# A change to a kernel

A Trainium2 kernel in raw Bass. Each change is traced through the code before it is run; then its result is given, and at the end why.

## The inputs

From the reference program:

~~~python
D_MODEL = 1024
BATCH = 1
SEQ = 256
DEPTH = 2
NORM_EPS = 1e-6
ROPE_THETA = 500000.0
A_HEADS = 4
A_HEAD_DIM = 64
A_WIDTH = A_HEADS * A_HEAD_DIM
A_DECAY_LORA = 64
A_ICLR_LORA = 64
A_GATE_LORA = 160
A_GN_EPS = 64e-5
A_SIZES = (A_WIDTH, A_WIDTH, A_WIDTH, A_DECAY_LORA, A_ICLR_LORA, A_GATE_LORA)
A_PROJ = sum(A_SIZES)
B_HEADS = 4
B_HEAD_DIM = 64
B_WIDTH = B_HEADS * B_HEAD_DIM
B_ROT_DIM = B_HEAD_DIM // 4
B_PATTERNS = ((128, 1), (512, 4), (2048, 16))
B_BLOCK = 128
B_PROJ = 3 * B_WIDTH
C_HEADS = 4
C_NOPE_DIM = 128
C_ROPE_DIM = 64
C_V_DIM = 128
C_Q_LORA = 256
C_KV_LORA = 128
C_WIDTH = C_HEADS * C_V_DIM
C_Q_BLOCK = 128
C_PROJ = C_Q_LORA + C_KV_LORA + C_ROPE_DIM
MIX_WIDTH = A_WIDTH + B_WIDTH + C_WIDTH
P_TOTAL = A_PROJ + B_PROJ + C_PROJ
D_FF = ((8 * D_MODEL + 767) // 768) * 256
HEAD_DIM = 64
MEM_HEADS = 4
MEM_WIDTH = MEM_HEADS * HEAD_DIM
SB_HEADS = (D_MODEL - MEM_WIDTH) // (2 * HEAD_DIM)
MOBA_HEADS = SB_HEADS
SB_WIDTH = SB_HEADS * HEAD_DIM
def setup_inputs(seed=0):
    out = dict(first_inputs(seed))
    for name, value in second_inputs(seed + 1).items():
        if name != "x":
            out[name + "_2"] = value
    return out
def setup_inputs(seed=0):
    import zlib
    import numpy as np
    out = dict(_drawn_inputs(seed))
    spreads = {}
    factors = {'attn_norm_g': 2.669,
     'a_decay_up': 5.286,
     'a_k_k': 7.391,
     'a_k_a': 5.259,
     'a_ln_w': 6.452,
     'a_ln_b': 5.55,
     'c_q_norm_g': 8.0,
     'c_kv_norm_g': 8.0,
     'final_norm_g': 2.668,
     'norm_g_2': 5.115,
     'mem_norm_g_2': 8.0,
     'final_norm_g_2': 2.797}
    for name, (base, spread) in spreads.items():
        noise = np.random.default_rng([zlib.crc32(name.encode()), seed]).standard_normal(out[name].shape)
        drawn = base * np.exp(spread * noise) if base else spread * noise
        out[name] = __import__('jax').numpy.asarray(drawn.astype(out[name].dtype))
    for name, factor in factors.items():
        out[name] = (out[name] * factor).astype(out[name].dtype)
    return out
~~~

## The kernel

This version passes the check below. Parts that the changes do not touch are left out, as marked.

~~~python
import math
from contextlib import ExitStack
import numpy as np
import concourse.bass as bass
from concourse import mybir
fp32 = mybir.dt.float32
f32r = mybir.dt.float32r
i32 = mybir.dt.int32
ALU = mybir.AluOpType
ACT = mybir.ActivationFunctionType
AX = mybir.AxisListType
T, D, DEPTH, P = 256, 1024, 2, 128
NT = T // P
# ... lines 14 to 20 left out
CL = 64
NJ = T // CL
# ... lines 23 to 44 left out
    at = 0
# ... lines 46 to 51 left out
_columns("first", [("within", 512), ("maskg", 128), ("lev", 5 * 64), ("nlev0", 64), ("nlev0t", 64), ("ident64", 64), ("center", 128),
                   ("rotc", 128), ("dup", 128), ("dil", 384)])
_columns("second", [("sbneg", 384), ("sbbias", 384), ("trisb", 128), ("cos2", 256), ("sin2", 256)])
def constants():
    c = {array: np.zeros((P, w), np.float32) for array, w in WIDTH.items()}
    def put(name, a):
        array, at, w = CONSTS[name]
        c[array][:, at:at + w] = np.asarray(a, np.float32).reshape(P, w)
    p = np.arange(P)
    row, col = p[:, None], p[None, :]
    same = (row // CL) == (col // CL)
# ... lines 63 to 65 left out
    key, query = row % CL, np.arange(CL)[None, :]
# ... lines 67 to 69 left out
    put("nlev0", np.where(level(key, query, 1), -1.0, 0.0))
    put("nlev0t", np.where(level(query, key, 1), -1.0, 0.0))
    put("ident64", key == query)
    put("center", (row == col) - same / CL)
    put("within", np.broadcast_to(np.arange(512)[None, :] % CL > 0, (P, 512)))
# ... lines 75 to 101 left out
    ch = p % HD
# ... lines 103 to 110 left out
class Chain:
    def __init__(self, K, eng, own):
        self.K, self.eng, self.own = K, eng, own
    def post(self, ins, name=None):
        ins.then_inc(*self.K.up(name or self.own))
# ... lines 116 to 118 left out
    def __call__(self, ins, name=None):
        self.post(ins, name)
        self.sync(name)
class Stream:
    PIECES = 2
    def __init__(self, K):
        self.K, self.nc = K, K.nc
# ... lines 126 to 137 left out
        self.first = 0
    def piece(self, ap, p):
        return ap[:, p * self.width:(p + 1) * self.width]
    def has(self, i):
        return self.first + i < len(self.src)
    def load_piece(self, sp, i, p):
        g = self.first + i
        sp.dma_start(self.piece(self.raw[g % self.RAW], p), self.piece(self.src[g], p)).then_inc(
            self.K.sem(f"first_piece{p}"), 16)
    def load(self, sp, i):
        g = self.first + i
# ... lines 149 to 154 left out
    def split_hi(self, act, i, p):
        g = self.first + i
# ... lines 157 to 163 left out
        self.nc.scalar.activation(hi, self.piece(self.raw[g % self.RAW], p), ACT.Copy).then_inc(self.hi_ready, 1)
    def split_lo(self, dve, i, p):
        g = self.first + i
# ... lines 167 to 170 left out
    def arrived(self, pe, i, p):
        pe.wait_ge(self.lo_ready, self.PIECES * (self.first + i) + p + 1)
    def used(self, eng, i):
        eng.wait_ge(self.chunk_used, self.first + i)
    def slot(self, i):
        return self.split[(self.first + i) % self.SPL]
def two(ap):
    return ap.rearrange("p (j t) -> p j t", j=2)
class Kernel:
    def __init__(self, nc, ctx, io):
        self.nc, self.ctx, self.io = nc, ctx, io
        self.sems, self.total, self.base, self.named = {}, {}, {}, {}
        self.X = self.sb("x_res", [P, KT, T])
        self.HI = self.sb("act_hi", [P, KT, T], f32r)
        self.LO = self.sb("act_lo", [P, KT, T], f32r)
        self.PRMS = self.sb("prm", [P, WIDTH["prm"] + N_PRMS])
        self.st = Stream(self)
        self.SQ = self.sb("squares", [P, 3, 512])
        self.RSALL = self.sb("norm_rs", [P, T + NT])
        self.RSB, self.RS = self.RSALL[:, 0:T], self.RSALL[:, T:T + NT]
        self.cst_sb = {"both": self.sb("consts_both", [P, WIDTH["both"]]), "prm": self.PRMS}
        self.banks = [ctx.enter_context(nc.psum_tensor(f"bank{i}", [P, 512], fp32)) for i in range(8)]
    def sb(self, name, shape, dt=fp32, c=None):
        self.named[name] = self.named.get(name, -1) + 1
        name = f"{name}_{self.named[name]}" if c else name
        return (c or self.ctx).enter_context(self.nc.sbuf_tensor(name, shape, dt))
    def sem(self, name):
        if name not in self.sems:
            self.sems[name] = self.ctx.enter_context(self.nc.semaphore(name))
        return self.sems[name]
    def begin(self, chunks_before):
        self.base = dict(self.total)
        self.st.first += chunks_before
    def up(self, name, n=1):
        self.total[name] = self.total.get(name, 0) + n
        return self.sem(name), n
    def at(self, name, n):
        return self.sem(name), self.base.get(name, 0) + n
    def cst(self, name):
        array, at, w = CONSTS[name]
        return self.cst_sb[array][:, at:at + w]
    def prm(self, at, n=1):
        return self.PRMS[:, WIDTH["prm"] + at:WIDTH["prm"] + at + n]
class Norm:
    def __init__(self, K, n, chunk, gain):
        self.K, self.nc, self.n, self.chunk, self.gain = K, K.nc, n, chunk, gain
# ... lines 217 to 228 left out
    def x_add(self, dve, p, bank):
        x = self.K.X[:, 2 * p:2 * p + 2, :]
        self.wait_out(dve, p)
        self.nc.vector.tensor_tensor(x, x, two(bank[:, :]), ALU.add).then_inc(self.K.sem("x_new"), 1)
# ... lines 233 to 260 left out
    def spread(self, pe, bank):
        pe.wait_ge(self.K.sem("square_sum"), 4 * self.n + 4)
        total, ones = self.K.SQ[:, 2, 0:T], self.K.cst("ones")
        for t in range(NT):
            self.nc.tensor.matmul(bank[:, T + t:T + t + 1], total[:, t * P:(t + 1) * P], ones[:, 0:1], start=True, stop=True)
        self.nc.tensor.matmul(bank[:, 0:T], ones, total, start=True, stop=True).then_inc(self.K.sem("rms_sum"), 1)
    def root(self, act, bank):
        act.wait_ge(self.K.sem("rms_sum"), self.n + 1)
        self.nc.scalar.activation(self.K.RSALL[:, :], bank[:, 0:T + NT], ACT.Sqrt, scale=1.0 / D,
# ... lines 270 to 276 left out
class FoldedNorm(Norm):
# ... lines 278 to 302 left out
    def scaled_spread(self, pe, bank):
        pe.wait_ge(self.K.sem("scaled_sum"), 4)
        total, ones = self.SQ2[:, 2, 0:T], self.K.cst("ones")
        for t in range(NT):
            self.nc.tensor.matmul(bank[:, T + t:T + t + 1], total[:, t * P:(t + 1) * P], ones[:, 0:1], start=True, stop=True)
        self.nc.tensor.matmul(bank[:, 0:T], ones, total, start=True, stop=True).then_inc(self.K.sem("scaled_rms_sum"), 1)
# ... lines 309 to 312 left out
    def scaled_mean(self, dve, bank):
        RS, step = self.K.RSALL, self.K.sem("scaled_mean")
        dve.wait_ge(self.K.sem("scaled_rms_sum"), 1)
        self.nc.vector.tensor_tensor(RS[:, :], bank[:, 0:T + NT], self.R1[:, :], ALU.mult).then_inc(step, 1)
# ... lines 317 to 333 left out
class Attention:
    def __init__(self, K, c, tag, groups, bank):
        self.K, self.groups = K, groups
        self.banks = K.banks[bank:bank + 4]
# ... lines 338 to 344 left out
    def scores(self, g, kt, score, ts=range(NT)):
        for t in ts:
            n = kt[t]
            for x in range(self.groups[g]):
                bank = self.banks[(2 if t == 0 else 0) + x % 2]
                ins = score(bank[:, (x // 2) * n:(x // 2 + 1) * n], x, t, n)
            ins.then_inc(*self.K.up("scores"))
    def softmax_max(self, dve, ch, g, kt, scale, bias, ts=range(NT)):
        V, nh = self.K.nc.vector, self.groups[g]
        for t in ts:
# ... lines 355 to 357 left out
            for b in range(2):
                src = self.banks[(2 if t == 0 else 0) + b][:, 0:i * n].rearrange("p (i n) -> p i n", i=i)
                dst = self.PRS[g][:, t, b:nh:2, 0:n]
                if bias is None:
                    ch.post(V.tensor_scalar(dst, src, by, None, ALU.mult))
                else:
                    row = bias[t].rearrange("p (i n) -> p i n", i=1).to_broadcast([P, i, n])
                    ch.post(V.scalar_tensor_tensor(dst, src, by, row, ALU.mult, ALU.add))
# ... lines 366 to 376 left out
    def softmax_div(self, dve, ch, g, kt, ts=range(NT)):
        V, nh = self.K.nc.vector, self.groups[g]
# ... lines 379 to 398 left out
    def copy_T(self, act, g, kt):
        w = kt[0] + kt[1]
        for x in range(self.groups[g]):
            act.wait_ge(*self.K.at("probs_T", self.before(g) + x + 1))
            self.K.nc.scalar.activation(self.PRT[:, x, 0:w], self.banks[x][:, 0:w],
                                        ACT.Copy).then_inc(*self.K.up("probs_T_sb"))
# ... lines 405 to 413 left out
def stage_start(K, block, norm, gains, first):
    nc, io, sem, st, up, at = K.nc, K.io, K.sem, K.st, K.up, K.at
    V, S = nc.vector, nc.scalar
    @block.sync
    def _(sp):
# ... lines 419 to 427 left out
        sp.dma_start(first["positions"], io["positions"]).then_inc(sem("pos_in"), 16)
# ... lines 429 to 444 left out
        ch = Chain(K, dve, "dve_step")
# ... lines 446 to 455 left out
def stage_mix1(K, block, c, layer, norm, after, first):
    nc, io, sem, cst, banks, st, up, at = K.nc, K.io, K.sem, K.cst, K.banks, K.st, K.up, K.at
    V, S, TE, G = nc.vector, nc.scalar, nc.tensor, nc.gpsimd
    HI, LO, RT = K.HI, K.LO, first["rope_tables"]
    N = N_MIX1
    SML = first["small_w"]
# ... lines 462 to 465 left out
    MHI, MLO = first["mixed_hi"], first["mixed_lo"]
# ... lines 467 to 475 left out
    chunks = lambda ap: ap.rearrange("p (u c) -> p u c", c=CL)
# ... lines 477 to 482 left out
    AD, RD = two(flat(9)), two(flat(10))
    KD, BD, BON = two(flat(11)), two(flat(12)), two(flat(3))
    VT, KTT, BTT = (flat(x).rearrange("p (u c) -> p u c", c=CL) for x in (0, 5, 6))
    RHS = RW[:, 7:9, :].rearrange("p a (u e c) -> p (a u) e c", e=2, c=CL)
    WU = K.sb("solved", [P, 8, 2, CL], c=c)
    MTS = RW[:, 15, 0:256].rearrange("p (j i c) -> p j i c", j=2, i=2)
    RP = flat(13).rearrange("p (i j c) -> p i j c", i=2, j=NJ)
    ST = RW[:, 14, 0:384].rearrange("p (j i c) -> p j i c", j=3, i=2)
    YQ, YA, YC = flat(2), flat(1), two(flat(12))
    att.PRS[1] = RW[:, 5:9, :].rearrange("p t (x n) -> p t x n", x=2).rearrange("p (t y) x n -> p t (y x) n", t=NT)
# ... lines 493 to 498 stand in the diff
    pos, ang, turns, r = (XY[:, t, e, :, :].rearrange("p u c -> p (u c)") for t in range(NT) for e in range(2))
    SINS = TI.rearrange("p (e u) c -> p e (u c)", e=2)
    CN = att.PRT[:, 0:2, :].rearrange("p a (b t) -> p (a b) t", b=2)[:, 0:3, :]
    CQN = PJ[:, T_K:T_K + 4, :]
    CKN = PJ[:, T_BQ:T_BQ + 4, :]
    CQR = PJ[:, T_CQ:T_CQ + 2, :]
# ... lines 505 to 507 left out
    RSQ = K.sb("lat_rs", [P, NT], c=c)
    R1, R2 = K.sb("rope_a", [P, 2, T], c=c), K.sb("rope_b", [P, 2, T], c=c)
    RSB2 = K.RSB.rearrange("p (j t) -> p j t", j=1).to_broadcast([P, 2, T])
    prm = lambda q, i=0, n=1: K.prm(layer * N_PRM + q + i, n)
# ... lines 512 to 517 stand in the diff
    c2 = float(np.float32(int((2 * math.pi - c1) * 2 ** 21) / 2 ** 21))
    c3 = 2 * math.pi - c1 - c2
    magic = 1.5 * 2.0 ** 23
    pi = float(np.nextafter(np.float32(math.pi), np.float32(0)))
    def rope_turns(dve, ch):
# ... lines 523 to 527 left out
    def rope_angles(dve, ch):
        for part in (c1, c2, c3):
            ch(V.scalar_tensor_tensor(ang[:, :], turns[:, :], -part, ang[:, :], ALU.mult, ALU.add))
        ch.post(V.tensor_scalar(SINS[:, 1, :], ang[:, :], pi, -pi, ALU.min, ALU.max), "angles")
        ch(V.tensor_scalar(turns[:, :], ang[:, :], math.pi / 2, -2 * math.pi, ALU.is_gt, ALU.mult))
        ch(V.scalar_tensor_tensor(r[:, :], ang[:, :], math.pi / 2, turns[:, :], ALU.add, ALU.add))
        ch.post(V.tensor_scalar(SINS[:, 0, :], r[:, :], pi, -pi, ALU.min, ALU.max), "angles")
    def rope_sines(act):
        act.wait_ge(*at("angles", 2))
        for half in range(2):
            w = slice(64 * half, 64 * half + 64)
# ... lines 539 to 545 left out
    def rope(src, rot, f, dst, ch, name):
        ch.post(V.tensor_tensor(R1[:, :, :], src, RT[:, 2 * f:2 * f + 1, :].to_broadcast([P, 2, T]), ALU.mult))
        ch(V.tensor_tensor(R2[:, :, :], two(rot), RT[:, 2 * f + 1:2 * f + 2, :].to_broadcast([P, 2, T]), ALU.mult))
        ch(V.tensor_tensor(dst, R1[:, :, :], R2[:, :, :], ALU.add), name)
    def rope_one(src, rot, f, dst, ch, name):
        ch.post(V.tensor_tensor(R1[:, 0, :], src, RT[:, 2 * f, :], ALU.mult))
# ... lines 552 to 557 left out
    def mix_shift(act, q):
        act.wait_ge(*at("projected", q + 1))
# ... lines 560 to 605 left out
    def tokens_pe(pe, n):
        if n == 0:
            pe.wait_ge(*at("kr_ready", 3))
            pe.wait_ge(*at("projected", 4))
        else:
            pe.wait_ge(*at("b_ready", 1))
            pe.wait_ge(*at("projected", 6))
        src, bank = ((KD, 7), (BD, 5))[n]
        for t in range(NT):
            for i in range(2):
                last = TE.transpose(by_unit(banks[bank], t, i),
                                    src[:, i, t * P:(t + 1) * P], cst("ident"))
        last.then_inc(*up("tokens_T"))
    def grams_pe(pe, t):
# ... lines 620 to 626 left out
        for i in range(2):
            for kb, src in enumerate((KD, BD)):
                for hb in range(2):
                    for jj in range(2):
                        at_, tok = (2 * i + kb) * P, slice(i * T + (2 * t + jj) * CL, i * T + (2 * t + jj + 1) * CL)
                        last = TE.matmul(banks[2 * t + hb][part(jj), at_:at_ + P],
                                         src[part(hb), i, (2 * t + jj) * CL:(2 * t + jj + 1) * CL],
                                         AR[part(hb), :, tok], start=True, stop=True)
        last.then_inc(*up("grams"))
    def a_tokens_pe(pe):
        pe.wait_ge(*at("tokens", 1))
        for t in range(NT):
            for i in range(2):
                last = TE.transpose(by_unit(banks[4], t, i),
                                    AD[:, i, t * P:(t + 1) * P], cst("ident"))
        last.then_inc(*up("tokens_T"))
    def gram_t_pe(pe):
        pe.wait_ge(*at("grams_sb", 2))
        for t in range(NT):
            for i in range(2):
# ... lines 647 to 655 stand in the diff
        for u in range(8):
            for jj in range(2):
                last = TE.matmul(banks[5][part(jj), u * CL:(u + 1) * CL], GM[part(jj), u, 0, :], VT[part(jj), u, :],
                                 start=True, stop=True)
# ... lines 660 to 679 stand in the diff
        pe.wait_ge(*at("inv_xy", 11 + t))
        for x in range(4):
            for jj in range(2):
                last = TE.matmul(banks[t][part(jj), x * P:(x + 1) * P], XY[part(jj), t, 1, x, :],
                                 RHS[part(jj), 4 * t + x, :, :], start=True, stop=True)
        last.then_inc(*up("solve"))
    def carry_pe(pe):
        pe.wait_ge(*at("solved", 2))
        for i in range(2):
            for hb in range(2):
                for j in (1, 2):
                    u, jj = unit(j // 2, 2 * i + hb), j % 2
                    last = TE.matmul(banks[3 - jj][part(hb), i * CL:(i + 1) * CL], WU[part(jj), u, 0, :],
                                     BTT[part(jj), u, :], start=True, stop=True)
        for i in range(2):
            for hb in range(2):
                for j in (1, 2, 3):
                    u, jj = unit(j // 2, 2 * i + hb), j % 2
                    at_ = (2 + 2 * i + j // 2) * CL if jj else (2 + i) * CL
# ... lines 699 to 713 stand in the diff
        for hb in range(2):
            for x in range(4):
                for jj in range(2):
                    u = unit(x // 2, 2 * (x % 2) + hb)
                    o = banks[2 + hb][part(jj), x * CL:(x + 1) * CL]
                    TE.matmul(o, GM[part(jj), u, 1, :], VT[part(jj), u, :], start=(x == 0), stop=False)
                    last = TE.matmul(o, GM[part(jj), u, 3, :], WU[part(jj), u, 1, :], start=False, stop=False)
        last.then_inc(*up("y_chunk"))
    def state_pe(pe, j):
        pe.wait_ge(*at("carried", j))
        pe.wait_ge(*at("chunk_sum", j + 1))
        pe.wait_ge(*at("state", j))
        for i in range(2):
            for hb in range(2):
                at_ = (j // 2 * 2 + i) * CL
                last = TE.matmul(banks[j % 2][part(hb), at_:at_ + CL], MTS[part(hb), j - 1, i, :],
                                 ST[part(hb), j - 1, i, :], start=False, stop=(i == 1))
        last.then_inc(*up("state_sum"))
    def y_pe(pe):
        pe.wait_ge(*at("y_chunk", 1))
        pe.wait_ge(*at("state", 3))
        for j in (1, 2, 3):
            for i in range(2):
                for hb in range(2):
                    jj, x = j % 2, 2 * (j // 2) + i
                    last = TE.matmul(banks[2 + hb][part(jj), x * CL:(x + 1) * CL], RP[part(hb), i, j, :],
                                     ST[part(hb), j - 1, i, :], start=False, stop=(j >= 2 and i == 1))
# ... lines 741 to 750 left out
    LAT_KT, LAT_BIAS = [P, T], [cst("causal")[:, P:T], cst("causal")]
    LAT_SCALE = (128 + 64) ** -0.5
    rows = lambda x: slice(64 * (x % 2), 64 * (x % 2) + 64)
    def turn_pe(pe, n):
        pe.wait_ge(*at("projected", 7 + n))
# ... lines 756 to 809 left out
    def lat_scores_pe(pe, t):
        if t == 1:
            pe.wait_ge(*at("yb_lo", 1))
        n, tok = LAT_KT[t], slice(t * P, (t + 1) * P)
        score = lambda x: att.banks[(2 if t == 0 else 0) + x % 2][:, (x // 2) * n:(x // 2 + 1) * n]
        for i in range(2):
            for x in (2 * i, 2 * i + 1):
                TE.matmul(score(x), CQN[:, x, tok], CKN[:, x, 0:n], start=True, stop=False)
            for x in (2 * i, 2 * i + 1):
                last = TE.matmul(score(x), CQR[rows(x), i, tok], CKR[rows(x), 0:n], start=False, stop=True)
# ... lines 820 to 825 left out
    def proj_part(pe, q, p):
        hi, lo = st.slot(q)
        bank = banks[4 + q % 4]
        if p == 0 and q >= 4:
            pe.wait_ge(*at("projected", q - 3))
# ... lines 831 to 836 left out
        for k in (2 * p, 2 * p + 1):
            for x in range(2):
                o, w = bank[:, x * T:(x + 1) * T], slice(k * T + x * P, k * T + (x + 1) * P)
# ... lines 840 to 845 left out
                else:
                    tok, w = slice(x * P, (x + 1) * P), slice(k * T, (k + 1) * T)
                    TE.matmul(o, HI[:, k, tok], hi[:, w], start=(k == 0 and x == 0), stop=False)
                    TE.matmul(o, HI[:, k, tok], lo[:, w], start=False, stop=False)
                    last = TE.matmul(o, LO[:, k, tok], hi[:, w], start=False, stop=(k == KT - 1 and x == 1))
# ... lines 851 to 855 left out
    def out_part(pe, q, p):
# ... lines 857 to 863 left out
        for x, (k, o) in enumerate(steps):
            w, out = slice((4 * p + x) * P, (4 * p + x + 1) * P), banks[o // 2][:, (o % 2) * T:(o % 2 + 1) * T]
# ... lines 866 to 872 left out
    def shift(act, q):
        act.wait_ge(*at("projected", q + 1))
# ... lines 875 to 909 left out
    def gate_out(act):
        act.wait_ge(*at("gate_sum", 1))
        S.activation(GG[:, :, :], two(banks[2][:, :]), ACT.Copy).then_inc(*up("gate_out"))
# ... lines 913 to 918 left out
        S.activation(ER, ER, ACT.Exp, scale=HALF_DECAY, bias=cst("zero")).then_inc(*up("decays"))
        S.activation(EA, EA, ACT.Exp, scale=HALF_DECAY, bias=cst("zero")).then_inc(*up("decays"))
# ... lines 921 to 932 left out
    def tokens_sb(act, n):
        dst, bank = ((VT, 4), (KTT, 7), (BTT, 5), (RHS[:, :, 0, :], 4), (RHS[:, :, 1, :], 5))[n]
        act.wait_ge(*at("tokens_T", n + 1))
        S.activation(dst, chunks(banks[bank][:, :]), ACT.Copy).then_inc(*up("tokens"))
    def lat_squares_key(act):
        act.wait_ge(*at("projected", 2))
        S.activation(SQ[:, 0, :], PJ[:, T_CKV, :], ACT.Square, bias=cst("zero")).then_inc(*up("lat_sq"))
    def lat_squares_query(act):
        act.wait_ge(*at("projected", 6))
        S.activation(SQ[:, 1:3, :], PJ[:, T_CQ:T_CQ + 2, :], ACT.Square, bias=cst("zero")).then_inc(*up("lat_sq"))
        for k in range(2):
            S.activation(CN[:, 1 + k, :], PJ[:, T_CQ + k, :], ACT.Identity, bias=cst("zero"),
                         scale=prm(Q_CQ, k)).then_inc(*up("cq_scaled"))
    def lat_root(act):
        act.wait_ge(*at("lat_ss", 1))
        S.activation(R1[:, 0, :], banks[5][:, 0:T], ACT.Sqrt, scale=1.0 / 128,
# ... lines 949 to 954 stand in the diff
                        each(cst("lev")[:, lv * CL:(lv + 1) * CL], 4), ALU.mult).then_inc(*up("inv_t"))
    def dil_values_sb(act):
        st.used(act, C_IN1)
        for t in range(NT):
            S.activation(DV[:, t, :], banks[4][:, t * T:(t + 1) * T], ACT.Copy,
                         scale=K.RS[:, t:t + 1]).then_inc(*up("v_projected"))
    def solved(act, t):
        act.wait_ge(*at("solve", t + 1))
        S.activation(WU[:, 4 * t:4 * t + 4, :, :], banks[t][:, :].rearrange("p (u e c) -> p u e c", u=4, e=2),
                     ACT.Copy, scale=-1.0).then_inc(*up("solved"))
    def lat_sb(act, n):
        act.wait_ge(*at("lat_out", n + 1))
        if n == 3:
            S.activation(CKR, banks[5][:, 0:T], ACT.Copy).then_inc(*up("lat_sb"))
        elif n < 6:
            dst, bank = {0: (CQN[:, 0:2, :], 6), 1: (CQN[:, 2:4, :], 7), 2: (CQR, 4),
                         4: (CKN[:, 0:2, :], 6), 5: (CKN[:, 2:4, :], 7)}[n]
            S.activation(dst, two(banks[bank][:, :]), ACT.Copy).then_inc(*up("lat_sb"))
        else:
            S.activation(CV[:, n - 6, :], banks[n][:, :], ACT.Copy).then_inc(*up("lat_sb"))
    def y_squares(act):
        act.wait_ge(*at("y_sum", 1))
        for hb in range(2):
            S.activation(YQ[:, hb * T:(hb + 1) * T], banks[2 + hb][:, 0:T], ACT.Square,
# ... lines 979 to 982 left out
    def ya_hi(act):
        act.wait_ge(*at("ya_out", 1))
        S.activation(MHI[:, 0:2, :], YC[:, :, :], ACT.Copy).then_inc(*up("ya_hi"))
    def yb_hi(act):
        act.wait_ge(*at("values", 1))
        S.activation(MHI[:, 2:4, :], two(banks[4][:, :]), ACT.Copy).then_inc(*up("yb_hi"))
    def yc_hi(act):
        act.wait_ge(*at("values", 2))
        for i in range(2):
            S.activation(MHI[:, 4 + 2 * i:6 + 2 * i, :], two(banks[4 + i][:, :]), ACT.Copy).then_inc(*up("yc_hi"))
    def evacuate(dve, q):
        st.used(dve, q + 1)
        V.tensor_tensor(PJ[:, 2 * q:2 * q + 2, :], two(banks[4 + q % 4][:, :]), RSB2,
                        ALU.mult).then_inc(*up("projected"))
# ... lines 997 to 1002 left out
    MID = CL // 2 - 1
# ... lines 1004 to 1008 left out
    def decay_centre(dve, ch):
        ch(V.tensor_tensor(chunks(ER), chunks(CUM), chunks(CUM)[:, :, MID:MID + 1].to_broadcast([P, 8, CL]),
# ... lines 1011 to 1013 left out
    def decay_steps(dve, ch):
        ch(V.tensor_tensor(FX[:, :, :], cum[:, :, 0:3, CL - 1], cum[:, :, 0:3, MID], ALU.subtract))
# ... lines 1016 to 1031 left out
    def removal(dve, ch):
        dve.wait_ge(*at("tanhs", 4))
        ch.post(V.scalar_tensor_tensor(B1[:, :, :], TA[:, :, :], 1.0, KK[:, :, :], ALU.add, ALU.mult))
        dve.wait_ge(*at("decays", 3))
        for i in range(2):
            V.tensor_tensor(AD[:, i, :], KK[:, i, :], EA[:, i * T:(i + 1) * T],
                            ALU.mult).then_inc(*up("a_ready"))
        ch.sync()
        ch(V.scalar_tensor_tensor(BD[:, :, :], B1[:, :, :], 0.5, EN[:, :, :], ALU.mult, ALU.mult), "b_ready")
# ... lines 1041 to 1049 left out
    def grams_mask(dve, t):
        mask = cst("maskg").rearrange("p (a c) -> p a c", a=1).to_broadcast([P, 4, P])
        dve.wait_ge(sem("first_in"), 16)
        dve.wait_ge(*at("grams", t + 1))
        for hb in range(2):
            n = 2 * t + hb
            V.tensor_tensor(GM[:, 2 * n:2 * n + 2, :, :].rearrange("p u (a e) c -> p (u a) (e c)", a=2),
                            banks[n][:, :].rearrange("p (a c) -> p a c", a=4), mask,
                            ALU.mult).then_inc(*up("grams_sb"))
    def inv_start_y(dve, ch, t):
        dve.wait_ge(*at("grams_sb", 2 * t + 2))
        ch.post(V.tensor_tensor(XY[:, t, 1, :, :], GM[:, 4 * t:4 * t + 4, 2, :], each(cst("nlev0"), 4), ALU.mult))
    def inv_start_x(dve, ch, t):
        dve.wait_ge(*at("gram_t", 1))
        for hb in range(2):
            ch.post(V.tensor_tensor(XY[:, t, 0, 2 * hb:2 * hb + 2, :], chunks(banks[hb][:, t * P:(t + 1) * P]),
                                    each(cst("nlev0t"), 2), ALU.mult))
    def inv_start(dve, ch):
        ch.sync()
        for t in range(NT):
            xy = XY[:, t, :, :, :].rearrange("p e u c -> p (e u) c")
            ch.post(V.tensor_tensor(xy, xy, each(cst("ident64"), 8), ALU.add), "inv_xy")
    def inv_step(dve, lv, t):
        first = 0 if lv < 4 else 1
        xy = XY[:, t, first:2, :, :].rearrange("p e u c -> p (e u) c")
        dve.wait_ge(*at("inv_prod", 2 * lv + t + 1))
        dve.wait_ge(*at("inv_xy", 2 * lv + t + 1))
        V.tensor_tensor(xy, xy, chunks(banks[2 + t][:, first * T:2 * T]),
                        ALU.subtract).then_inc(*up("inv_xy"))
    def lat_norm(dve, ch):
        dve.wait_ge(*at("lat_rms", 2))
        ch.post(V.reciprocal(RSQ[:, :], RSQ[:, :]))
        ch(V.reciprocal(R1[:, 0, :], R1[:, 0, :]))
        ch(V.scalar_tensor_tensor(CN[:, 0, :], PJ[:, T_CKV, :], prm(Q_CKV), R1[:, 0, :],
                                  ALU.mult, ALU.mult), "lat_norm")
        ch.post(V.tensor_scalar(RSQ[:, :], RSQ[:, :], LAT_SCALE, None, ALU.mult))
# ... lines 1086 to 1092 left out
    def carried(dve, ch):
        dve.wait_ge(*at("query", 1))
        for j in (1, 2):
            ch.post(V.tensor_tensor(MTS[:, j - 1, :, :], chunks(banks[3 - j % 2][:, 0:P]), each(cst("ident64"), 2),
                                    ALU.add), "carried")
    def query_sb(dve, ch):
        odd = lambda ap: ap.rearrange("p i (j c) -> p i j c", c=CL)[:, :, 1:4:2, :]
        ch.post(V.tensor_tensor(RP[:, :, 1:4:2, :], banks[2][:, P:P + T].rearrange("p (i j c) -> p i j c", i=2, j=2),
                                odd(RD), ALU.add), "query_sb")
        ch.post(V.tensor_tensor(RP[:, :, 2, :], chunks(banks[3][:, P:2 * P]), RD[:, :, 2 * CL:3 * CL], ALU.add),
                "query_sb")
    def state(dve, j):
        if j == 0:
            dve.wait_ge(*at("fx", 1))
            dve.wait_ge(*at("chunk_sum", 3))
        else:
            dve.wait_ge(*at("state_sum", j))
        V.tensor_tensor(ST[:, j, :, :], chunks(banks[j % 2][:, j // 2 * P:j // 2 * P + P]),
                        FX[:, :, j:j + 1].to_broadcast([P, 2, CL]), ALU.mult).then_inc(*up("state"))
# ... lines 1112 to 1119 left out
    def y_variance(dve):
        dve.wait_ge(*at("y_sq", 2))
        V.tensor_reduce(VAR[:, :], chunks(YQ), AX.X, ALU.add).then_inc(*up("y_ss"))
    def y_scale(dve, ch):
        dve.wait_ge(*at("y_std", 1))
        ch(V.reciprocal(VAR[:, :], VAR[:, :]))
        for hb in range(2):
            ch.post(V.tensor_tensor(YA.rearrange("p (x b c) -> p b x c", b=2, c=CL)[:, hb, :, :],
                                    chunks(banks[2 + hb][:, 0:T]),
                                    VAR[:, 4 * hb:4 * hb + 4].rearrange("p (u a) -> p u a", a=1).to_broadcast([P, 4, CL]),
# ... lines 1130 to 1148 left out
    def _(sp):
        st.load(sp, 2)
        if layer == 0:
            sp.dma_start(SML[:, 0:768], io["small"][0][:, 0:768]).then_inc(sem("small_in"), 16)
            sp.dma_start(K.cst_sb["first"][:, 0:512], io["consts_first"][:, 0:512]).then_inc(sem("within_in"), 16)
        st.load(sp, 3)
        if layer == 0:
            sp.dma_start(K.cst_sb["both"][:, :], io["consts_both"]).then_inc(sem("consts_in"), 16)
        st.load(sp, 4)
        if layer == 0:
            sp.dma_start(K.cst_sb["first"][:, 512:], io["consts_first"][:, 512:]).then_inc(sem("first_in"), 16)
# ... lines 1160 to 1168 left out
    def _(pe):
# ... lines 1170 to 1186 left out
        tokens_pe(pe, 1)
        grams_pe(pe, 0)
        proj(pe, 7, (0,))
        grams_pe(pe, 1)
        proj(pe, 7, (1,))
# ... lines 1192 to 1197 stand in the diff
        inv_t_pe(pe, 0, 0)
        inv_t_pe(pe, 0, 1)
        proj(pe, 7, (3,))
        inv_xy_pe(pe, 0, 0)
        inv_xy_pe(pe, 0, 1)
# ... lines 1203 to 1230 left out
        inv_xy_pe(pe, 4, 1)
        lat_turn_pe(pe)
        solve_pe(pe, 0)
        solve_pe(pe, 1)
# ... lines 1235 to 1242 stand in the diff
        state_pe(pe, 2)
        dil_values_pe(pe)
        lat_scores_pe(pe, 0)
        y_pe(pe)
# ... lines 1247 to 1264 left out
    def _(act):
# ... lines 1266 to 1296 left out
        tokens_sb(act, 0)
        tokens_sb(act, 1)
        lat_squares_query(act)
        tokens_sb(act, 2)
        st.split_hi(act, 8, 0)
# ... lines 1302 to 1307 stand in the diff
        st.split_hi(act, 9, 1)
        dil_values_sb(act)
        att.softmax_exp(act, 0, DIL_KT, (0,))
        lat_sb(act, 0)
        lat_sb(act, 1)
# ... lines 1313 to 1348 left out
    def _(dve):
        ch = Chain(K, dve, "dve_step")
# ... lines 1351 to 1353 left out
        ch.post(V.tensor_scalar(MU1[:, :], prm(Q_MU, 0, 9), -1.0, 1.0, ALU.mult, ALU.add), "params")
        ch.post(V.tensor_scalar(HALF[:, :], prm(Q_W0, 0, 4), 0.5, None, ALU.mult), "params")
        ch.post(V.tensor_scalar(KA2[:, 0, :], prm(Q_KA, 0, 2), 0.5, None, ALU.mult), "params")
        ch.post(V.tensor_scalar(KA2[:, 1, :], prm(Q_KA, 0, 2), -0.5, 1.0, ALU.mult, ALU.add), "params")
        ch.post(V.memset(SHF[:, :, 0:1], 0.0), "params")
# ... lines 1359 to 1483 left out
def stage_ffn(K, block, c, layer, norm, after, later):
    nc, io, sem, cst, banks, st, up, at = K.nc, K.io, K.sem, K.cst, K.banks, K.st, K.up, K.at
    V, S, TE = nc.vector, nc.scalar, nc.tensor
# ... lines 1487 to 1490 left out
    UPS = K.sb("up", [P, 2, T], c=c)
# ... lines 1492 to 1495 left out
    def proj_part(pe, i, p):
        hi, lo = st.slot(i)
        bank = banks[4 + i % 4]
# ... lines 1499 to 1502 left out
        for k in (2 * p, 2 * p + 1):
            for x in range(2):
                o, w = bank[:, x * T:(x + 1) * T], slice(k * T + x * P, k * T + (x + 1) * P)
# ... lines 1506 to 1512 left out
    def down_part(pe, i, p):
# ... lines 1514 to 1524 left out
        for x, (k, o) in enumerate(steps):
            w = slice((4 * p + x) * P, (4 * p + x + 1) * P)
# ... lines 1527 to 1547 left out
    def gated_hi(act, b):
        act.wait_ge(*at("gated", b + 1))
        S.activation(GHI[:, 2 * b:2 * b + 2, :], GU[:, :, :], ACT.Copy).then_inc(*up("gated_hi"))
# ... lines 1551 to 1616 left out
        ch = Chain(K, dve, "dve_step")
# ... lines 1618 to 1652 left out
def stage_mix2(K, block, c, layer, norm, after, second, out):
    nc, io, sem, cst, banks, st, up, at = K.nc, K.io, K.sem, K.cst, K.banks, K.st, K.up, K.at
    V, S, TE = nc.vector, nc.scalar, nc.tensor
# ... lines 1656 to 1678 left out
    rows = lambda x: slice(64 * (x % 2), 64 * (x % 2) + 64)
# ... lines 1680 to 1682 left out
    def projected(eng, q):
        if channel_major(q):
            eng.wait_ge(*at("projected", sum(channel_major(x) for x in range(q + 1))))
# ... lines 1686 to 1689 left out
    def proj_part(pe, q, p):
        hi, lo = st.slot(q)
        bank = proj_bank(q)
        if p == 0 and q >= 4:
            projected(pe, q - 2)
# ... lines 1695 to 1697 left out
        for k in (2 * p, 2 * p + 1):
            for x in range(2):
                o, w = bank[:, x * T:(x + 1) * T], slice(k * T + x * P, k * T + (x + 1) * P)
# ... lines 1701 to 1708 left out
                else:
                    tok, w = slice(x * P, (x + 1) * P), slice(k * T, (k + 1) * T)
                    TE.matmul(o, h[:, k, tok], hi[:, w], start=(k == 0 and x == 0), stop=False)
                    TE.matmul(o, h[:, k, tok], lo[:, w], start=False, stop=False)
                    last = TE.matmul(o, l[:, k, tok], hi[:, w], start=False, stop=(k == KT - 1 and x == 1))
# ... lines 1714 to 1718 left out
    def out_part(pe, q, p):
# ... lines 1720 to 1726 left out
        if q == 0 and p == 2:
            projected(pe, Q_GATE + 3)
        if p == 0:
            pe.wait_ge(*at("gated_lo", (1, 2, 3, 4)[q]))
        for x, (k, o) in enumerate(steps):
            if (q, p, x) == (2, 0, 2):
                pe.wait_ge(*at("gated_lo", 4))
            w, out = slice((4 * p + x) * P, (4 * p + x + 1) * P), banks[4 + o // 2][:, (o % 2) * T:(o % 2 + 1) * T]
# ... lines 1735 to 1746 left out
    def stick_scores(pe, h):
        if h == 0:
            projected(pe, 2)
# ... lines 1750 to 1767 left out
    def stick_values(pe, i):
        if i == 0:
            pe.wait_ge(*at("sb_arg", 6))
            projected(pe, Q_V + 1)
# ... lines 1772 to 1782 left out
    def stick_masked(dve, ch, h):
        dve.wait_ge(*at("sb_abs", h + 1))
        ch.post(V.scalar_tensor_tensor(ZS[:, h, :], banks[4 + h % 2][:, 0:384], SB_SCALE, cst("sbbias"),
                                       ALU.mult, ALU.add), "sb_zm")
    def stick_exp(act, x):
        act.wait_ge(*at("sb_abs", 3 * x + 3))
        w = slice(3 * x, 3 * x + 3)
        S.activation(LL[:, w, :], LL[:, w, :], ACT.Exp, scale=-1.0, bias=cst("zero")).then_inc(*up("sb_exp"))
    def stick_log(act, x):
        act.wait_ge(*at("sb_exp", x + 1))
        w = slice(3 * x, 3 * x + 3)
# ... lines 1794 to 1797 left out
    def stick_softplus(dve, ch, x):
        dve.wait_ge(*at("sb_l", x + 1))
        dve.wait_ge(*at("sb_zm", 3 * x + 3))
        w = slice(3 * x, 3 * x + 3)
        ch(V.scalar_tensor_tensor(LL[:, w, :], ZS[:, w, :], 0.0, LL[:, w, :], ALU.max, ALU.add), "sb_sp")
        ch(V.tensor_tensor(LM[:, w, :], LL[:, w, :], BC("sbneg", 3), ALU.mult), "sb_lom")
    def stick_args(dve, ch, h):
        dve.wait_ge(*at("sb_sum", h + 1))
        ch.post(V.tensor_tensor(LL[:, h, :], banks[4 + h % 2][:, 0:384], ZS[:, h, :], ALU.add), "sb_arg")
# ... lines 1807 to 1810 left out
    def soft_scores(pe, g, t):
# ... lines 1812 to 1820 left out
        if g == 2 and t == 0:
            pe.wait_ge(*at("maxes", 3))
            projected(pe, Q_MK)
# ... lines 1824 to 1836 left out
    def soft_values(pe, g):
        base, kt, _ = GROUPS[g]
        if g == 0:
            projected(pe, Q_V + 2)
        elif g == 1:
            pe.wait_ge(*at("out_sb", 3))
        else:
            projected(pe, Q_MV)
# ... lines 1845 to 1859 left out
    def turn(pe, i):
        projected(pe, Q_MB + i)
# ... lines 1862 to 1865 left out
    def rope(dve, ch, i):
# ... lines 1867 to 1869 left out
        ch.post(V.tensor_tensor(R1[:, :, :], src, tab("cos2"), ALU.mult))
        ch(V.tensor_tensor(R2[:, :, :], two(banks[i][:, :]), tab("sin2"), ALU.mult))
        ch(V.tensor_tensor(src, R1[:, :, :], R2[:, :, :], ALU.add), "roped")
    def gate(act, p):
        projected(act, Q_GATE + p)
# ... lines 1875 to 1878 left out
    def gated(dve, ch, p):
        w = slice(2 * p, 2 * p + 2)
# ... lines 1881 to 1883 left out
    def gated_hi(act, p):
        act.wait_ge(*at("gated", p + 1))
        S.activation(MHI[:, 2 * p:2 * p + 2, :], OUT[:, 2 * p:2 * p + 2, :], ACT.Copy).then_inc(*up("gated_hi"))
    def gated_lo(dve, p):
        w = slice(2 * p, 2 * p + 2)
# ... lines 1889 to 1891 left out
    def out_copy(act, bank, tile, n):
        src = bank[:, 0:n * T].rearrange("p (j t) -> p j t", j=n)
        S.activation(OUT[:, tile:tile + n, :], src, ACT.Copy).then_inc(*up("out_sb"))
# ... lines 1895 to 1901 left out
    def values_sb(act, q):
        st.used(act, q + 1)
        for t in range(NT):
            rs = K.RS if q < Q_MV else MRC
            dst = PV[:, q - Q_V, t, :] if q < Q_MV else MV[:, t, :]
            S.activation(dst, proj_bank(q)[:, t * T:(t + 1) * T], ACT.Copy,
# ... lines 1908 to 1936 left out
    def evacuate(dve, q):
# ... lines 1938 to 1943 left out
        V.tensor_tensor(dst, two(proj_bank(q)[:, :]), spread(row), ALU.mult).then_inc(*up("projected"))
# ... lines 1945 to 2137 left out
        ch = Chain(K, dve, "dve_step")
# ... lines 2139 to 2268 left out
class FinalNorm(Norm):
# ... lines 2270 to 2290 left out
    def root(self, act, bank):
        act.wait_ge(self.K.sem("rms_sum"), self.n + 1)
        self.nc.scalar.activation(self.K.RS, bank[:, 0:NT], ACT.Sqrt, scale=1.0 / D,
# ... lines 2294 to 2300 left out
    def rows_act(self, act, banks):
        self.wait_rs(act)
        act.wait_ge(self.K.sem("out_turned"), 1)
        for h in range(2):
            self.nc.scalar.activation(self.out_tile(0, h), banks[h][:, :], ACT.Copy,
# ... lines 2306 to 2318 left out
def program(nc, io, out):
    with ExitStack() as ctx:
        K = Kernel(nc, ctx, io)
        GAINS = K.sb("gains", [P, KT])
        block = ctx.enter_context(nc.Block())
        first, second = {}, {}
        with ExitStack() as c:
            norm = Norm(K, 0, 0, K.prm(Q_G, KT))
            first["rope_tables"] = K.sb("rope_tables", [P, 4, T], c=c)
            first["positions"] = K.sb("positions", [P, T], i32, c)[:, :]
            with ExitStack() as shared:
                first["small_w"] = K.sb("small_w", [P, N_SMALL + 4 * T], c=shared)[:, :]
            first["mixed_hi"], first["mixed_lo"] = (K.sb(f"mixed_{x}", [P, KT, T], f32r, c) for x in ("hi", "lo"))
            K.sb("small_w_end", [P, N_SMALL + 4 * T - 2 * KT * T], c=c)
            K.cst_sb["first"] = K.sb("consts_first", [P, WIDTH["first"]], c=c)
# ... lines 2334 to 2385 left out
def layout(a):
# ... lines 2387 to 2399 left out
    gate, up = (tiles_k(a[n], r(FF)) for n in ("ffn_w_gate", "ffn_w_up"))
# ... lines 2401 to 2411 left out
    first = np.concatenate([columns(p) for p in prm], 2)
# ... lines 2413 to 2432 left out
    part = lambda q: t[..., 256 * q:256 * (q + 1)]
# ... lines 2434 to 2455 left out
~~~

## The check

Each version is built for the chip and then run in the instruction-level simulator with its race detector on. The run must end, and the outputs must be finite and agree with the reference within bounds. A version can fail by a data race, a semaphore race, a deadlock, NaN or inf, wrong values, a read of memory that it has not written, or a refusal by the build. The simulator fills memory that was never written with NaN and refuses most reads of bytes that still belong to an earlier tile.

## Change 1, to the kernel above

~~~diff
--- before.py
+++ after.py
@@ -493,6 +493,7 @@
     GM = K.sb("grams", [P, 8, 4, CL], c=c)
     XY = K.sb("inv_xy", [P, NT, 2, 4, CL], c=c)
     TI = K.sb("inv_t", [P, 8, CL], c=c)
+    GF = K.sb("grams_swapped", [P, 2, 2, CL], c=c)
     FX = K.sb("decay_between", [P, 2, 3], c=c)
     VAR = K.sb("y_var", [P, 8], c=c)
     POSI = first["positions"]
@@ -512,6 +513,7 @@
     unit = lambda t, h: 4 * t + 2 * (h % 2) + h // 2
     by_unit = lambda bank, t, i: bank[:, t * T:(t + 1) * T].rearrange("p (b i c) -> p i b c", b=2, i=2)[:, i, :, :]
     part = lambda x: slice(64 * x, 64 * x + 64)
+    side = lambda x, jj: part((x + jj) % 2)
     each = lambda ap, n: ap.rearrange("p (u c) -> p u c", u=1).to_broadcast([P, n, CL])
     HALF_DECAY = 0.5 * DECAY
     c1 = 6.28125
@@ -647,9 +649,18 @@
                 for hb in range(2):
                     for jj in range(2):
                         tok, at_ = slice((2 * t + jj) * CL, (2 * t + jj + 1) * CL), (2 * t + i) * CL
-                        last = TE.matmul(banks[hb][part(jj), at_:at_ + CL], AD[part(hb), i, tok],
+                        last = TE.matmul(banks[hb][side(i, jj), at_:at_ + CL], AD[part(hb), i, tok],
                                          BD[part(hb), i, tok], start=True, stop=True)
         last.then_inc(*up("gram_t"))
+    def gram_swapped_pe(pe):
+        pe.wait_ge(*at("projected", 7))
+        for t in range(NT):
+            for hb in range(2):
+                for jj in range(2):
+                    tok, at_ = slice((2 * t + jj) * CL, (2 * t + jj + 1) * CL), (2 * t + hb) * CL
+                    last = TE.matmul(banks[6][side(1, jj), at_:at_ + CL], BD[part(hb), 1, tok],
+                                     AD[part(hb), 1, tok], start=True, stop=True)
+        last.then_inc(*up("gram_swapped"))
     def rhs_pe(pe):
         pe.wait_ge(*at("grams_sb", 4))
         pe.wait_ge(*at("tokens", 3))
@@ -660,20 +671,35 @@
         last.then_inc(*up("tokens_T"))
     def inv_t_pe(pe, lv, t):
         pe.wait_ge(*at("inv_xy", 2 * lv + t + 1))
+        if lv == 0:
+            pe.wait_ge(*at("gram_swapped_sb", 1))
         for x in range(4):
             for jj in range(2):
-                last = TE.matmul(banks[t][part(jj), x * CL:(x + 1) * CL], GM[part(jj), 4 * t + x, 2, :],
-                                 XY[part(jj), t, 0, x, :], start=True, stop=True)
+                gram = GF[side(1, jj), t, x // 2, :] if x % 2 else GM[part(jj), 4 * t + x, 2, :]
+                last = TE.matmul(banks[t][part(jj), x * CL:(x + 1) * CL], gram,
+                                 XY[side(x, jj), t, 0, x, :], start=True, stop=True)
         last.then_inc(*up("t_prod"))
     def inv_xy_pe(pe, lv, t):
         pe.wait_ge(*at("inv_t", 2 * lv + t + 1))
-        for x in range(4):
-            for jj in range(2):
-                if lv < 4:
-                    TE.matmul(banks[2 + t][part(jj), x * CL:(x + 1) * CL], XY[part(jj), t, 1, x, :],
-                              TI[part(jj), 4 * t + x, :], start=True, stop=True)
-                last = TE.matmul(banks[2 + t][part(jj), (4 + x) * CL:(5 + x) * CL], TI[part(jj), 4 * t + x, :],
-                                 XY[part(jj), t, 1, x, :], start=True, stop=True)
+        def upper(x, jj):
+            return TE.matmul(banks[2 + t][side(x, jj), x * CL:(x + 1) * CL], XY[part(jj), t, 1, x, :],
+                             TI[part(jj), 4 * t + x, :], start=True, stop=True)
+        def lower(x, jj):
+            return TE.matmul(banks[2 + t][part(jj), (4 + x) * CL:(5 + x) * CL], TI[part(jj), 4 * t + x, :],
+                             XY[part(jj), t, 1, x, :], start=True, stop=True)
+        for x in (0, 2):
+            if lv < 4:
+                upper(x, 0)
+                upper(x + 1, 0)
+                upper(x, 1)
+                lower(x, 0)
+                upper(x + 1, 1)
+                lower(x, 1)
+            else:
+                lower(x, 0)
+                lower(x, 1)
+            lower(x + 1, 0)
+            last = lower(x + 1, 1)
         last.then_inc(*up("inv_prod"))
     def solve_pe(pe, t):
         pe.wait_ge(*at("tokens", 5))
@@ -699,15 +725,16 @@
                     last = TE.matmul(banks[3 - jj][part(hb), at_:at_ + CL], WU[part(jj), u, 0, :],
                                      GM[part(jj), u, 3, :], start=True, stop=True)
         last.then_inc(*up("query"))
-    def chunk_pe(pe, j):
-        for hb in range(2):
-            for i in range(2):
-                u, jj = unit(j // 2, 2 * i + hb), j % 2
-                o = banks[jj][part(hb), (j // 2 * 2 + i) * CL:(j // 2 * 2 + i + 1) * CL]
-                TE.matmul(o, KTT[part(jj), u, :], VT[part(jj), u, :], start=(i == 0), stop=False)
-                last = TE.matmul(o, BTT[part(jj), u, :], WU[part(jj), u, 1, :], start=False,
-                                 stop=(j == 0 and i == 1))
-        last.then_inc(*up("chunk_sum"))
+    def chunk_pe(pe, js):
+        for i in range(2):
+            for n in range(2):
+                for hb in range(2):
+                    for j in js:
+                        u, jj = unit(j // 2, 2 * i + hb), j % 2
+                        o = banks[jj][part(hb), (j // 2 * 2 + i) * CL:(j // 2 * 2 + i + 1) * CL]
+                        k, v = ((KTT[part(jj), u, :], VT[part(jj), u, :]), (BTT[part(jj), u, :], WU[part(jj), u, 1, :]))[n]
+                        last = TE.matmul(o, k, v, start=(i == 0 and n == 0), stop=(j == 0 and i == 1 and n == 1))
+        last.then_inc(*up("chunk_sum", len(js)))
     def y_chunk_pe(pe):
         pe.wait_ge(*at("carried", 2))
         pe.wait_ge(*at("query_sb", 2))
@@ -949,6 +976,9 @@
                      bias=cst("eps")).then_inc(*up("lat_rms"))
         S.activation(RSQ[:, :], banks[5][:, T:T + NT], ACT.Sqrt, scale=1.0 / 256,
                      bias=cst("eps")).then_inc(*up("lat_rms"))
+    def gram_swapped_sb(act):
+        act.wait_ge(*at("gram_swapped", 1))
+        S.activation(GF.rearrange("p t b c -> p (t b c)"), banks[6][:, 0:T], ACT.Copy).then_inc(*up("gram_swapped_sb"))
     def inv_t_sb(dve, lv, t):
         dve.wait_ge(*at("t_prod", 2 * lv + t + 1))
         V.tensor_tensor(TI[:, 4 * t:4 * t + 4, :], chunks(banks[t][:, 0:T]),
@@ -1192,6 +1222,7 @@
         a_tokens_pe(pe)
         gram_t_pe(pe)
         rhs_pe(pe)
+        gram_swapped_pe(pe)
         proj(pe, 7, (2,))
         lat_squares_pe(pe)
         proj(pe, 8, (0,))
@@ -1235,8 +1266,8 @@
         lat_value_pe(pe, 0)
         carry_pe(pe)
         lat_value_pe(pe, 1)
-        for j in range(3):
-            chunk_pe(pe, j)
+        chunk_pe(pe, (0, 1))
+        chunk_pe(pe, (2,))
         dil_turn_pe(pe)
         state_pe(pe, 1)
         y_chunk_pe(pe)
@@ -1302,6 +1333,7 @@
         st.split_hi(act, 8, 1)
         tokens_sb(act, 3)
         tokens_sb(act, 4)
+        gram_swapped_sb(act)
         lat_root(act)
         gate_scale(act)
         st.split_hi(act, 9, 0)
~~~

### Trace

1. The diff, in order.
 - New SBUF tile `GF` [P,2,2,64] fp32, 1 KiB per partition.
 - New helper `side(x, jj) = part((x + jj) % 2)`.
 - `gram_t_pe` writes banks 0/1 at `side(i, jj)`.
 - New `gram_swapped_pe` writes bank 6, columns 0:256, and increments `gram_swapped`.
 - `inv_t_pe` takes `GF` for odd x and `XY[side(x, jj), t, 0, x]`, with a new wait on `gram_swapped_sb`.
 - `inv_xy_pe` puts the upper products at `side(x, jj)` of bank 2+t in a new order.
 - `chunk_pe` takes several j and increments `chunk_sum` by `len(js)`.
 - New `gram_swapped_sb` (ScalarE) copies bank 6 to `GF`.
 - Three call sites change: one added on PE, one on ScalarE, and the chunk loop.

2. Layout of the X half. `gram_t_pe` writes unit (t, hb, i) at column (2t+i)*64 of bank hb. `inv_start_x` copies `banks[hb][:, t*P:(t+1)*P]` into `XY[:, t, 0, 2*hb:2*hb+2, :]`, so x = 2hb+i and x%2 = i. Odd x therefore holds chunk jj in the other half, which is `side(x, jj)`. The identity constant is `key == query` with key = row % 64, the same in both halves, and `nlev0t` uses the same key and query. The swap leaves the values intact.

3. Operands of `inv_t_pe`. For x=1, jj=0: `GF[64:128, t, 0]` and `XY[64:128, t, 0, 1]`, output on 0:64. For x=2: `GM[part(jj)]` with `XY[part(jj)]`. Both operands always share their partitions. `GF` index b = x//2 = hb, written at (2t+hb)*64 in `gram_swapped_pe`, and `"p t b c -> p (t b c)"` gives the same offset.

4. Is unmasked `GF` equal to masked `GM[..., 2, :]` where it counts? The ScalarE copy applies no `maskg`. The product sums gram[k,m]*X[k,n], and `inv_t_sb` multiplies by `lev`. X is block lower triangular; for an entry kept at a level, m lies in the later half-block and k with n in the earlier one, so k < m and a causal mask is one there. The lines defining `maskg` and `lev` are left out. `inv_start_x` already takes the unmasked transposed gram with the same -1 level mask as the masked form, which fits this reading. The raw grams must be finite already, because `grams_mask` multiplies them by a mask and inf times 0 would be NaN. No wrong value shows.

5. Bank 6 lifetime. Projection 6 uses bank 4+6%4 = 6; `evacuate` of q=6 raises `projected` to 7, exactly the wait in `gram_swapped_pe`. The interleaved projections 7 and 8 use banks 7 and 4. `inv_t_pe(0, 0)` waits for `gram_swapped_sb` 1, so later PE writes to bank 6 after it follow the copy. `GF` is wholly written: 2 hb x 2 jj x 2 t regions fill 128 partitions x 256 columns. This reuse is ordered.

6. Deadlock through the new waits? ScalarE reaches `gram_swapped_sb` after `tokens_sb` 3 and 4, which need `tokens_T` 4 and 5 from `a_tokens_pe` and `rhs_pe`; PE issues both before `gram_swapped_pe`. `lat_root` comes after the copy on ScalarE, so its later PE producer does not block the copy. No cycle appears in the printed lines.

7. `chunk_pe(pe, (0, 1))`: j=0 goes to bank 0 and j=1 to bank 1. `start` is true only at i=0, n=0, once per bank and hb. At i=1, n=0 the columns have clear bits and are overwritten; n=1 adds. Then `(2,)` starts in bank 0, columns 128 and up, clearing bits of a finished j=0 group that gets no more additions. `chunk_sum` goes 2, then 3; waits of 2 and 3 in `state_pe(1)`, `state_pe(2)` and `state(0)` are met after their data. Rows part(0) reach only bank 0 and rows part(1) only bank 1.

8. Do two row tiles now meet in one bank and quadrant? The Trainium skill's PSUM page says different row tiles may not access the same bank at once, and that two TensorE writes from different row tiles of one tiling mode into one bank x quadrant were measured to raise the collision error. Matmuls completing in program order does not separate overlapping writes. The old `inv_t_pe` used rows part(jj) and output part(jj): row tile 0 to quadrants 0-1, row tile 64 to quadrants 2-3. Other printed code picks the bank by row half: `banks[2 * t + hb]` with `src[part(hb)]`, `banks[3 - jj]` with `WU[part(jj)]`. Where row tiles change on one region in `y_pe` and `state_pe`, PE waits on its own counter: `y_pe` on `y_chunk`, `state_pe` on `chunk_sum`.

9. Test on `gram_swapped_pe`, t=0. hb=0, jj=0: rows 0:64 to partitions 64:128 of bank 6; hb=0, jj=1: rows 0:64 to 0:64. hb=1, jj=0: rows 64:128 to 64:128; hb=1, jj=1: rows 64:128 to 0:64. Row tiles 0 and 64 both write both halves of bank 6. The only wait is `projected` 7 at the top; the only increment is on the last matmul. Nothing orders the two row tiles.

10. Same test on `inv_t_pe`, bank t. x=0, jj=1: rows 64:128 to 64:128. x=1, jj=0: rows 64:128 to 0:64. x=1, jj=1: rows 0:64 to 64:128. Again both row tiles write both halves with no wait. In `inv_xy_pe`, `upper(1, 0)` (rows 0:64 to 64:128) is directly followed by `upper(0, 1)` (rows 64:128 to 64:128), both in bank 2+t. Columns differ, but the rule goes by bank and quadrant.

11. `gram_t_pe` after the change: bank hb receives only rows part(hb), whichever side the output takes. That one stays clean.

12. Weighing. Arithmetic, lifetimes and counters close. The conflict in step 9 comes first in program order and recurs at every inversion level. The remaining doubt is whether the detector compares row tiles at bank x quadrant or only at overlapping bytes; the bytes here are disjoint, and a byte-only check would let this version through. The consistent banking by row half makes the stricter check likelier. The forecast is a PSUM bank conflict, first in `gram_swapped_pe`.

Verdict before the run: it fails with a data race (chance of passing: 36 in 100).

### Result

The version failed with a data race.

~~~text
PsumBankConflict: PSUM bank conflict (core 0): PE WRITE(bank6) and the earlier PE WRITE(bank6) both use PSUM bank 6, partitions 64-95, and nothing orders them: the earlier instruction is PE instruction #454 and engine PE is only synchronized with PE instructions through #405. PSUM collision: two Tensor Engine matmuls from different row tiles (stationary operands at SBUF partitions 0 and 64, tiling mode 64x64) write the same PSUM bank quadrant (partitions 64-127 and 64-127) without ordering. The PE array runs different row tiles of one tiling mode concurrently; on trn2 this is NRT error 1004 (PSUM_COLLISION) at 4 or more fp32 columns per matmul and silently wrong sums at 1-2 columns.
Prior Instruction I-677 :  PE Matmult wait:S[projected]>=7 out=[dt.float32@bank6_set+32768:[[512, 64], [1, 64]]] in=[dt.float32@rwkv_bufs_0_set+4864:[[8192, 64], [1, 64]], dt.float32@rwkv_bufs_0_set+6400:[[8192, 64], [1, 64]]] start_tensor_calc=True stop_tensor_calc=True tile_size=(64, 64) tile_position=(0, 64) 
Current Instruction I-679 :  PE Matmult out=[dt.float32@bank6_set+32832:[[512, 64], [1, 64]]] in=[dt.float32@rwkv_bufs_0_set+529152:[[8192, 64], [1, 64]], dt.float32@rwkv_bufs_0_set+530688:[[8192, 64], [1, 64]]] start_tensor_calc=True stop_tensor_calc=True tile_size=(64, 64) tile_position=(64, 64) 
~~~

## Trying a fix

Steps 9 and 10 found it. Instruction 454, I-677, is `hb=0, jj=0, t=0`; I-679 is `hb=1, jj=0`, same half of bank 6. Self-waits must separate opposing row tiles in `gram_swapped_pe`, `inv_t_pe` and `inv_xy_pe`; `gram_swapped` serves as their counter, without another semaphore.

~~~diff
--- before.py
+++ after.py
@@ -653,8 +653,13 @@
                                          BD[part(hb), i, tok], start=True, stop=True)
         last.then_inc(*up("gram_t"))
+    def flip_pe(pe, last):
+        last.then_inc(*up("gram_swapped"))
+        pe.wait_ge(sem("gram_swapped"), K.total["gram_swapped"])
     def gram_swapped_pe(pe):
         pe.wait_ge(*at("projected", 7))
-        for t in range(NT):
-            for hb in range(2):
+        for hb in range(2):
+            if hb == 1:
+                flip_pe(pe, last)
+            for t in range(NT):
                 for jj in range(2):
                     tok, at_ = slice((2 * t + jj) * CL, (2 * t + jj + 1) * CL), (2 * t + hb) * CL
@@ -674,5 +679,7 @@
         if lv == 0:
             pe.wait_ge(*at("gram_swapped_sb", 1))
-        for x in range(4):
+        for x in (0, 2, 1, 3):
+            if x == 1:
+                flip_pe(pe, last)
             for jj in range(2):
                 gram = GF[side(1, jj), t, x // 2, :] if x % 2 else GM[part(jj), 4 * t + x, 2, :]
@@ -688,17 +695,14 @@
             return TE.matmul(banks[2 + t][part(jj), (4 + x) * CL:(5 + x) * CL], TI[part(jj), 4 * t + x, :],
                              XY[part(jj), t, 1, x, :], start=True, stop=True)
-        for x in (0, 2):
-            if lv < 4:
-                upper(x, 0)
-                upper(x + 1, 0)
-                upper(x, 1)
-                lower(x, 0)
-                upper(x + 1, 1)
-                lower(x, 1)
-            else:
-                lower(x, 0)
-                lower(x, 1)
-            lower(x + 1, 0)
-            last = lower(x + 1, 1)
+        for x in range(4):
+            for jj in range(2):
+                if lv < 4 and x % 2 == 0:
+                    upper(x, jj)
+                last = lower(x, jj)
+        if lv < 4:
+            flip_pe(pe, last)
+            for x in (1, 3):
+                for jj in range(2):
+                    last = upper(x, jj)
         last.then_inc(*up("inv_prod"))
     def solve_pe(pe, t):
@@ -978,5 +982,5 @@
                      bias=cst("eps")).then_inc(*up("lat_rms"))
     def gram_swapped_sb(act):
-        act.wait_ge(*at("gram_swapped", 1))
+        act.wait_ge(*at("gram_swapped", 2))
         S.activation(GF.rearrange("p t b c -> p (t b c)"), banks[6][:, 0:T], ACT.Copy).then_inc(*up("gram_swapped_sb"))
     def inv_t_sb(dve, lv, t):
~~~

Before each `flip_pe` every half of the bank sees one row tile; after it the other. The wait counts PE's own earlier increments, so it cannot deadlock. ScalarE now needs 2 from `gram_swapped`; the next increment comes in `inv_t_pe`, behind `gram_swapped_sb`, so after that wait. No semaphore is added to the failing version's. What remains is a hidden fault, such as unmasked `GF` values or the new `chunk_pe` order, and it looks small. Chance of passing: 83 in 100.

The patched version passed the check.

The pass bears out the self-waits and the count of 2; the patched version was not run on a chip. The fault is cured, since PE now waits between opposing row tiles. The patch gives up their overlap and the interleaved order of `upper` and `lower` that the change wrote; the swapped layout, `GF` and the new `chunk_pe` stay. The hunks in `inv_t_pe` and `inv_xy_pe` were not tested alone.

## Why change 1 failed

The deciding rule stands in the message and on the PSUM page of the Trainium skill: two TensorE writes from different row tiles of one tiling mode may not hit one PSUM bank and quadrant unordered. Disjoint columns do not help.

Before the change, `inv_t_pe` and `inv_xy_pe` took rows `part(jj)` to output `part(jj)`, so each half of a bank saw one row tile, and `gram_swapped_pe` did not exist.

The fault is real on a chip: the page measured error 1004 at 4 or more fp32 columns, and these matmuls write 64. This kernel on a chip is not run.

The trace in hindsight. The forecast was right. Steps 8 and 9 decided it, and both hold: one supplied the rule, the other the pair that was reported.

The result settles the doubt of step 12: the check goes by bank and quadrant, since the reported columns are disjoint. Step 4 rests partly on the unprinted definitions of `maskg` and `lev`. The patched version keeps the unmasked `GF` and its outputs agree within bounds, which supports that step without showing those lines.

The second conflicts of step 10, in `inv_t_pe` (bank t) and `inv_xy_pe` (bank 2+t), were not reached in the first run. By the code they break the same rule, and the patched version orders both.

To carry over. When a change moves the operands or the output of row-tiled matmuls, or puts several of them in one bank, list row tile, tiling mode, bank and output quadrants for each matmul, and look for two row tiles of one tiling mode in one bank and quadrant with neither a wait on the earlier one's completion nor an explicit drain between them, even where the columns differ.
